# A change to a kernel

A Trainium2 kernel in Tile for eight cores. Each change is traced through the code before it is run; then its result is given, and at the end why.

## The inputs

From the reference program:

~~~python
D_MODEL = 2048
BATCH = 1
SEQ = 512
DEPTH = 1
N_META = 16
MIX_WIDTH = D_MODEL
SSM_WIDTH = MIX_WIDTH // 2
ATTN_WIDTH = MIX_WIDTH - SSM_WIDTH
SSM_GROUP_CH = 16
SSM_GROUPS = SSM_WIDTH // SSM_GROUP_CH
SSM_STATE = 64
ATTN_HEAD_DIM = 64
ATTN_HEADS = ATTN_WIDTH // ATTN_HEAD_DIM
Q_BLOCK = 128
D_FF = (11 * D_MODEL) // 4
CONV_W = 3
IN_PROJ = SSM_WIDTH + 3 * ATTN_WIDTH
RMS_EPS = 1e-6
DT_MIN = 1e-3
DT_MAX = 1e-1
kernel_name = "hymba_s5_stickbreak_convffn"
_first_inputs = setup_float32
_narrow_inputs = setup_float32
~~~

The reference program's inputs, by name, type and shape, before any split over the cores:

~~~text
x: bfloat16 [1, 512, 2048]
meta_tokens: bfloat16 [16, 2048]
norm_mix_g: bfloat16 [1, 2048]
w_in: bfloat16 [1, 2048, 4096]
ssm_lambda_re: bfloat16 [1, 64, 64]
ssm_lambda_im: bfloat16 [1, 64, 64]
ssm_log_dt: bfloat16 [1, 64]
ssm_b_re: bfloat16 [1, 64, 64, 16]
ssm_b_im: bfloat16 [1, 64, 64, 16]
ssm_c_re: bfloat16 [1, 64, 16, 64]
ssm_c_im: bfloat16 [1, 64, 16, 64]
ssm_d: bfloat16 [1, 64, 16]
w_glu: bfloat16 [1, 1024, 1024]
b_glu: bfloat16 [1, 1024]
g_ssm_out: bfloat16 [1, 1024]
g_attn_out: bfloat16 [1, 1024]
w_out: bfloat16 [1, 2048, 2048]
norm_ffn_g: bfloat16 [1, 2048]
w_up: bfloat16 [1, 2048, 11264]
conv_w: bfloat16 [1, 3, 11264]
conv_b: bfloat16 [1, 11264]
w_down: bfloat16 [1, 5632, 2048]
norm_final_g: bfloat16 [2048]
~~~

## The kernel

This version passes the check below. Parts that the changes do not touch are left out, as marked.

~~~python
import math
import numpy as np
import concourse.bass as bass
from concourse import mybir
ACT = mybir.ActivationFunctionType
OP = mybir.AluOpType
F32 = mybir.dt.float32
BF = mybir.dt.bfloat16
ds = bass.ds
DUMP = None
EPS = 1e-6
NT = 528
# ... lines 13 to 15 left out
    sp = {k: (None, W8, None) for k in ("ssm_lambda_re", "ssm_lambda_im", "ssm_d")}
    sp["ssm_log_dt"] = (None, W8)
    for k in ("ssm_b_re", "ssm_b_im", "ssm_c_re", "ssm_c_im"):
        sp[k] = (None, W8, None, None)
    for k in ("w_glu", "w_out", "w_down"):
        sp[k] = (None, None, W8)
    for k in ("b_glu", "g_ssm_out", "g_attn_out", "norm_ffn_g"):
        sp[k] = (None, W8)
# ... lines 24 to 26 left out
C_ID, C_TRI, C_NID, C_CV, C_KV, C_END = 0, 128, 256, 384, 450, 467
# ... lines 28 to 37 left out
KT = [(0, 16), (16, 128), (144, 128), (272, 128), (400, 128)]
PARTS = {
    "A": [(0, 14, 2, "E"), (0, 16, 256, ""), (1, 16, 256, ""), (2, 144, 128, "")],
    "B": [(0, 272, 256, ""), (1, 272, 256, ""), (2, 272, 256, ""), (3, 272, 256, ""), (4, 400, 128, "")],
}
TURN = 6.283185
# ... lines 44 to 47 left out
def body(tc, ins, outs):
    nc = tc.nc
    out = outs[0]
    V, S, G, T = nc.vector, nc.scalar, nc.gpsimd, nc.tensor
    GROUPS = [list(range(8))]
    def dump(name, ap, dt=F32):
        if DUMP is None:
            return
        d = nc.dram_tensor("dump_" + name, list(ap.shape), dt)
        nc.sync.dma_start(out=d[:], in_=ap)
        DUMP.append((name, "dump_" + name))
    ctab_d = nc.inline_tensor(const_table(), name="ctab")
    chain = []
    def load(dst, src, depth=3):
        d = nc.sync.dma_start(out=dst, in_=src)
        if len(chain) >= depth:
            tc.add_manual_dep(d.ins, chain[-depth].ins.name,
                              mybir.DependencyInfo(mybir.DependencyClass.Sync, mybir.DependencyReason.DATA), reason="pace the loads")
        chain.append(d)
        return d
    with (
        tc.tile_pool(name="per", bufs=1) as P0,
        tc.psum_pool(name="ps", bufs=8) as PS,
    ):
        def bank(dt=F32):
            return PS.tile([128, 512 if dt == F32 else 1024], dt, name="bank", tag="bank")
        def pt(pool, shape, dt, name, tag=None):
            return pool.tile(shape, dt, name=name, tag=tag or name)
        cb = pt(P0, [128, C_END], BF, "cb")
        identb = cb[:, C_ID:C_ID + 128]
# ... lines 78 to 80 left out
        ones = pt(P0, [128, 128], F32, "ones")
        noneb = pt(P0, [128, 128], BF, "noneb")
        mhalf = pt(P0, [128, 1], F32, "mhalf")
        hpi = pt(P0, [128, 1], F32, "hpi")
        warm = pt(P0, [128, 1], F32, "warm")
        mh = mhalf[:]
        prm = pt(P0, [128, 45], F32, "prm")
        gmix, bglu, gssm, gatt, gffn = prm[:, 0:16], prm[:, 40:41], prm[:, 41:42], prm[:, 42:43], prm[:, 43:45]
        wglu = pt(P0, [128, 8, 128], BF, "wglu")
        wout = pt(P0, [128, 16, 256], BF, "wout")
        wupa = pt(P0, [128, 16, 2, 256], BF, "wupa")
        wupb = pt(P0, [128, 16, 2, 448], BF, "wupb")
        ht = pt(P0, [128, 5, 256], F32, "ht")
        xT = [pt(P0, [128, 8, 264], BF, f"xT{c}") for c in range(4)]
        xTv = [t[:, :, 0:256].rearrange("p r (k t) -> p r k t", k=4) for t in xT]
        hgA = [xT[0][:, :, 0:258], xT[1][:, :, 0:258]]
        hgB = [xT[2][:, :, 0:256], xT[3][:, :, 0:256]]
        stF = pt(P0, [128, 8, 5], F32, "stF")
        cw = pt(P0, [128, 6, 8], F32, "cw")
        def rstd_cols(tot, n, pool, name, ncol):
            r = pt(pool, [128, ncol], F32, name)
            V.tensor_scalar(r[:], tot, n, EPS, OP.mult, OP.add)
            G.tensor_tensor(r[:], r[:], mh.to_broadcast([128, ncol]), OP.pow)
            return r
# ... lines 105 to 122 left out
        def total(src, ncol, pool, name):
            t = pt(pool, [128, ncol], F32, name)
            V.tensor_reduce(t[:], src[:].rearrange("p r t -> p t r"), mybir.AxisListType.X, OP.add)
            return t
# ... lines 127 to 136 left out
        mix_ctx = tc.tile_pool(name="mix", bufs=1)
        PM = mix_ctx.__enter__()
        Yg = [pt(PM, [128, 8, 4, 66], BF, f"Yg{h}") for h in range(2)]
        YsA = pt(PM, [128, 8, 258], BF, "YsA")
        YsB = pt(PM, [128, 8, 256], BF, "YsB")
        YaA = pt(PM, [128, 8, 258], BF, "YaA")
        YaB = pt(PM, [128, 8, 256], BF, "YaB")
        stS = pt(PM, [128, 8, 5], F32, "stS")
        stA = pt(PM, [128, 8, 3], F32, "stA")
# ... lines 146 to 152 stand in the diff
        xtok = pt(PM, [128, 5, 256], BF, "xtok")
        Z = pt(PM, [128, 8, 240], BF, "Z")
        M1 = pt(PM, [128, 8, 128], BF, "M1")
        Dd = pt(PM, [128, 8, 128], BF, "Dd")
        M2x = pt(PM, [128, 8, 192], BF, "M2x")
        M3 = pt(PM, [128, 8, 9, 16], BF, "M3")
        M3s = pt(PM, [128, 8, 8, 16], BF, "M3s")
        SIN = pt(PM, [128, 8, 66], F32, "SIN")
        COS = pt(PM, [128, 8, 66], F32, "COS")
        SINs = pt(PM, [128, 8, 66], F32, "SINs")
        r8 = pt(PM, [128, 8, 66], F32, "r8")
        early_ctx = tc.tile_pool(name="early", bufs=1, side="right", reuse_waits="tile")
        PE_ = early_ctx.__enter__()
# ... lines 166 to 173 stand in the diff
                sem = sems.pop(0)
                inc = cc.remote_dma_broadcast_einops(dst, src, remote_sem=sem, repeat=pattern)
                cc.wait_inc(sem, inc, acquire=[dst])
            xs = pt(PE_, [80, 2048], BF, "xs")
            nc.sync.dma_start(out=cb[:], in_=ctab_d[:, :])
            nc.sync.dma_start(out=xs[0:64, :], in_=ins["x"][0])
            nc.sync.dma_start(out=xs[64:80, :], in_=ins["meta_tokens"][:, :])
            pr = pt(PE_, [32, 128], BF, "pr")
            pr3 = pt(PE_, [8, 128], BF, "pr3")
# ... lines 183 to 193 stand in the diff
            win = {}
            def load_win(blk, gate=None):
                win[blk] = PE_.tile([128, 16, 128], BF, name=f"win{blk}", tag=f"win{blk % 3}")
                if gate is not None:
                    V.tensor_copy(win[blk][0:1, 0:16:8, 0:1], gate)
                for hf in range(2):
                    load(win[blk][:, hf * 8:hf * 8 + 8, :], wv[:, hf * 8:hf * 8 + 8, ds(pid * 128 + blk * 1024, 128)], 8)
            load_win(0)
            Bh = pt(PE_, [128, 2, 8, 16], BF, "Bh")
# ... lines 203 to 206 left out
                nc.sync.dma_start(out=Cn[:, ri], in_=ins[nm][0].rearrange("g h p -> (g h) p").unsqueeze(1).to_broadcast([128, 2, 64]))
            mo = pt(PE_, [2, 256], BF, "mo")
            V.memset(onesb[:], 1.0)
            V.memset(ones[:], 1.0)
# ... lines 211 to 234 stand in the diff
                return pt(PP, list(shape), F32, f"sm{n_[0]}")[:]
            def tt(a, b, op, o=None):
                o = sm() if o is None else o
# ... lines 238 to 242 left out
                return o
            def stt(a, s, b, op0, op1, o=None):
                o = sm() if o is None else o
# ... lines 246 to 253 stand in the diff
            x1 = tt(lr, dl, OP.mult)
            kv = cb[:, C_KV:C_KV + 17]
            bk = lambda a: a.unsqueeze(2).to_broadcast([128, 8, 17])
            kvb = kv.unsqueeze(1).to_broadcast([128, 8, 17])
            def round_off(a, shape):
                r, f, m = sm(shape), sm(shape), sm(shape)
                V.tensor_scalar(r, a, MAGIC, MAGIC, OP.add, OP.subtract)
                V.tensor_tensor(f, a, r, OP.subtract)
# ... lines 262 to 292 stand in the diff
            V.tensor_tensor(xk, bk(x1), kvb, OP.mult)
            mag = sm((128, 8, 17))
            S.activation(mag, xk, ACT.Exp)
            tnh = sm()
# ... lines 297 to 312 stand in the diff
            V.scalar_tensor_tensor(angm, angf, -1.0, angf, OP.mult, OP.max)
            s1 = sm(); S.activation(s1, thf, ACT.Sin, scale=TURN)
            s2 = sm(); S.activation(s2, thf, ACT.Sin, scale=TURN / 2)
# ... lines 316 to 340 left out
            ar, ai, nai = (sm((128, 8, 17)) for _ in range(3))
            V.tensor_tensor(ar, ck, mag, OP.mult)
            V.tensor_tensor(ai, sk, mag, OP.mult)
            V.tensor_scalar(nai, ai, -1.0, None, OP.mult)
# ... lines 345 to 358 stand in the diff
                T.transpose(b[:, 0:128], Cn[:, ri].rearrange("p d s -> p (d s)"), identb)
                t = pt(PP, [128, 8, 16], F32, f"Pc{ri}")
                S.copy(t[:].rearrange("p g h -> p (g h)"), b[:, 0:128])
                Pc.append(t)
            Q1, Q2 = sm((128, 8, 9)), sm((128, 8, 9))
            V.tensor_copy(Q1[0:64], ar[0:64, :, 0:9])
# ... lines 365 to 387 stand in the diff
                for g in range(4):
                    for j in range(8):
                        T.matmul(b[:, g * 66:g * 66 + 66], lhsT=Z[:, hf * 4 + g, 112 - 16 * j:240 - 16 * j], rhs=uph[:, j, :],
                                 start=(j == 0), stop=(j == 7), skip_group_check=True)
                S.copy(U[:, hf * 4:hf * 4 + 4, :].rearrange("p g c -> p (g c)"), b[:, 0:264])
# ... lines 393 to 401 stand in the diff
                load(wout[:, hf * 8:hf * 8 + 8, :], ins["w_out"][0, hf * 1024:hf * 1024 + 1024, :].rearrange("(k p) c -> p k c", p=128))
            nc.sync.dma_start(out=mo[:], in_=ins["meta_tokens"][14:16, ds(pid * 256, 256)])
            nc.sync.dma_start(out=pr2[0:1, :], in_=ins["b_glu"][:, :])
# ... lines 405 to 409 left out
            for gv in range(2):
                o = pid * 704 + gv * 5632
                nc.sync.dma_start(out=cr[gv * 4:gv * 4 + 3, :], in_=ins["conv_w"][0, :, ds(o, 704)])
# ... lines 413 to 425 stand in the diff
                bS.append((bs, bx))
                for g in range(4):
# ... lines 428 to 437 stand in the diff
            for hf in range(2):
                bs, bx = bS[hf]
                sl = slice(hf * 4, hf * 4 + 4)
                fl = lambda t: t[:, sl, :].rearrange("p g c -> p (g c)")
                V.tensor_tensor(fl(Gr), bs[:, 0:264], fl(COS), OP.mult)
                V.tensor_tensor(fl(t2), bx[:, 0:264], fl(SINs), OP.mult)
# ... lines 444 to 450 stand in the diff
                    gg = hf * 4 + g
                    for j in range(8):
                        T.matmul(b[:, g * 128 + 16 * j:g * 128 + 128],
# ... lines 454 to 463 stand in the diff
                    T.matmul(by[:, o:o + 66], lhsT=Dd[:, g0 + g, :], rhs=U[:, g0 + g, :], start=True, stop=False, skip_group_check=True)
# ... lines 465 to 481 stand in the diff
                for i in range(4):
                    for g in range(8):
                        T.matmul(b[:, i * 66:i * 66 + 66], lhsT=Z[:, hf * 4 + i, 112 - 16 * g:240 - 16 * g], rhs=yb[:, g, :],
# ... lines 485 to 495 stand in the diff
                T.transpose(b[:, 8 + i * 8:16 + i * 8], cr[:, i * 128:i * 128 + 128], identb[0:8, 0:8])
            T.transpose(b[:, 48:52], crh[:], identb[0:4, 0:4])
            V.tensor_copy(prm[:, 40:45], b[:, 0:5])
# ... lines 499 to 541 stand in the diff
                    hi, tt_, q0, n, kw, k0, diag = st[(nm, i, e)]
                    pb = bank()
                    for h in range(2):
                        o = h * n
                        T.matmul(pb[0:kw, o:o + n], lhsT=nidb[0:kw, 0:kw], rhs=tt_[0:kw, h, :], start=True, stop=False, skip_group_check=True)
                        later = [] if e else [p for p in PARTS[nm] if p[0] > i]
                        T.matmul(pb[0:kw, o:o + n], lhsT=trib[0:kw, 0:kw], rhs=hi[0:kw, h, :], start=False, stop=not later, skip_group_check=True)
                        for x, (i2, q2, n2, _) in enumerate(later):
                            d = q2 - q0
                            T.matmul(pb[0:kw, o + d:o + n], lhsT=noneb[:, 0:kw], rhs=st[(nm, i2, "")][0][:, h, :], start=False,
                                     stop=(x == len(later) - 1), skip_group_check=True)
                    wt = pt(PT, [128, 2, n], BF, f"wt{nm}{i}{e}")
                    S.activation(wt[0:kw].rearrange("p h n -> p (h n)"), pb[0:kw, 0:2 * n], ACT.Exp)
                    if diag:
                        w = min(n, 128)
# ... lines 557 to 563 stand in the diff
                for grp in ([w for w in wts[nm] if w[5]], [w for w in wts[nm] if not w[5]]):
                    for x, (wt, i, q0, n, kw, e) in enumerate(grp):
                        for h in range(2):
                            T.matmul(ob[:, q0 - c0:q0 - c0 + n], lhsT=vpad[0:kw, i, h, :], rhs=wt[0:kw, h, :],
                                     start=(x == 0 and h == 0), stop=(x == len(grp) - 1 and h == 1), skip_group_check=True)
                send = pt(PT, [128, nq], BF, "asend" + nm)
                V.tensor_scalar(send[:], ob[:, 0:nq], gatt, None, OP.mult)
                sqa = pt(PT, [128, nq], BF, "sqa" + nm)
# ... lines 572 to 589 stand in the diff
            sq = pt(PT, [128, NT], BF, "sqs")
            for hf in range(2):
                b = bank()
                for r in range(8):
                    T.matmul(b[:, 0:264], lhsT=wglu[:, r, :], rhs=Yg[hf][:, r, :, :], start=(r == 0), stop=(r == 7))
                isl = slice(hf * 4, hf * 4 + 4)
                S.activation(th[:, isl, :].rearrange("p i c -> p (i c)"), b[:, 0:264], ACT.Tanh, bias=bgh[:], scale=0.5)
# ... lines 597 to 609 stand in the diff
            hb = pt(PT, [128, 5, 256], BF, "hb")
            hj = pt(PT, [128, 256], BF, "hj")
            stf = pt(PT, [128, 5], F32, "stf")
            V.memset(stf[:], 1.0)
            def wo(j, base, Y):
                t0, w, hf, o, _ = TILES[j]
                b = bank()
# ... lines 617 to 649 stand in the diff
                        T.transpose(bt[m][:, o:o + w], hb[0:w, j, m * 128:m * 128 + 128], identb[0:w, 0:w])
                hx = pt(PT, [128, 2, n], BF, "hx" + nm)
                if hf == 1:
                    bcast(stF[:], stf[:], "R p f -> S p R f")
# ... lines 654 to 661 stand in the diff
              tc.tile_pool(name="ffw", bufs=2, reuse_waits="tile") as PW):
            ffn(nc, tc, ins, out, pt, PF, PW, bank, load, hgA, hgB, stF, ht, cw, wupa, wupb, identb, mh,
                total, rstd_cols, rows_from_cols, GROUPS, dump)
def ffn(nc, tc, ins, out, pt, PF, PW, bank, load, hgA, hgB, stF, ht, cw, wupa, wupb, identb, mh,
        total, rstd_cols, rows_from_cols, GROUPS, dump):
    V, S, G, T = nc.vector, nc.scalar, nc.gpsimd, nc.tensor
    HALF = ((hgA, 0, 258), (hgB, 258, 256))
    tot = total(stF, 5, PF, "totF")
    rF = rstd_cols(tot[:], 1.0 / 2048, PF, "rF", 5)
    ag = [pt(PF, [128, 8, 512], BF, f"ag{i}") for i in range(5)]
    agh = pt(PF, [64, 8, 512], BF, "agh")
    ah = pt(PF, [128, 4, 512], BF, "ah")
    fo = [pt(PF, [128, 8, 256], BF, f"fo{t}") for t in range(4)]
    fs = [pt(PF, [128, 8, (1, 1, 1, 2)[t]], F32, f"fs{t}") for t in range(4)]
    wd = pt(PF, [128, 8, 5, 256], BF, "wd")
    wdh = pt(PF, [128, 4, 256], BF, "wdh")
    wuph = pt(PF, [128, 16, 2, 64], BF, "wuph")
    for c in range(2):
        G.tensor_copy(wuph[:, c * 8:c * 8 + 8], wupb[:, c * 8:c * 8 + 8, :, 384:448])
    wdv = ins["w_down"][0].rearrange("(r x) c -> r x c", r=8)
    gfb = pt(PF, [128, 256], BF, "gfb")
    V.tensor_copy(wd[0:1, 0, 0, 0:1], ht[0:1, 4, 0:1])
    for r in range(8):
        load(wd[:, r], wdv[r, 0:640, :].rearrange("(i p) c -> p i c", p=128))
    load(wdh[0:64], wdv[0:8:2, 640:704, :].rearrange("r p c -> p r c"))
    load(wdh[64:128], wdv[1:8:2, 640:704, :].rearrange("r p c -> p r c"))
    load(gfb[:], ins["norm_final_g"][:].partition_broadcast(128))
    with tc.collective(
        replica_groups=GROUPS,
        shared_outs=[t[:] for t in (agh, *ag, *fo, *fs)],
        sems=15,
    ) as cc:
        sems = list(cc.sems)
# ... lines 695 to 716 left out
        def send(dst, src):
            sem = sems.pop(0)
            inc = cc.remote_dma_broadcast_einops(dst, src, remote_sem=sem, repeat="R p f -> S p R f")
            cc.wait_inc(sem, inc, acquire=[dst])
        def tile_lhs(i, gv):
            if i < 2:
                return lambda k: wupa[:, k, gv, i * 128:i * 128 + 128]
            return lambda k: wupb[:, k, gv, i * 128 - 256:i * 128 - 128]
        def full_tile(i):
            bg = up_mms(tile_lhs(i, 0))
            bv = up_mms(tile_lhs(i, 1))
            zg = up_evac(bg, "g")
            cg = conv(zg, lambda t: cw[:, i, t:t + 1], "g")
            sg = PW.tile([128, 512], BF, name="sg", tag="sg")
# ... lines 731 to 753 left out
        def down(t, parts, c0=0, cw_=256, last=False):
# ... lines 755 to 763 left out
        def sums(t):
            sem = sems.pop(0)
            inc = cc.remote_dma_broadcast_einops(fs[t][:], fq[t][:], remote_sem=sem, repeat="R p f -> S p R f")
            cc.wait_inc(sem, inc, acquire=[fs[t][:]])
        def evac(t, c0=0, cw_=256):
            b = fb[t + (c0 > 0)]
            fx = PW.tile([128, 256], BF, name="fx", tag="fx")
            jk = PW.tile([128, 256], BF, name="jk", tag="jk")
            fh = PW.tile([128, 256], F32, name="fh", tag="fh")
            h = int(c0 > 0)
            V.tensor_tensor(fh[:, 0:cw_], b[:, 0:cw_], ht[:, 1 + t, c0:c0 + cw_], OP.add)
            S.activation(jk[:, 0:cw_], fh[:, 0:cw_], ACT.Square, accum_out=fq[t][:, h:h + 1])
            V.tensor_tensor(fx[:, 0:cw_], fh[:, 0:cw_], gfb[:, c0:c0 + cw_], OP.mult)
            if c0 + cw_ == 256:
                sums(t)
            sem = sems.pop(0)
            dst = fo[t][:, :, c0:c0 + cw_]
            inc = cc.remote_dma_broadcast_einops(dst, fx[:, 0:cw_], remote_sem=sem, repeat="R p f -> S p R f")
            cc.wait_inc(sem, inc, acquire=[dst])
# ... lines 783 to 812 left out
~~~

## The check

Each version is built for the chip and then run in the instruction-level simulator with its race detector on. The run must end, and the outputs must be finite and agree with the reference within bounds. A version can fail by a data race, a semaphore race, a deadlock, NaN or inf, wrong values, a read of memory that it has not written, or a refusal by the build. The simulator fills memory that was never written with NaN and refuses most reads of bytes that still belong to an earlier tile. Tile gives a tile its slot at its first write; tiles of one tag take their slots in the order in which the code first writes them, while other ready work may be reordered; a deadlock over slots is found when the kernel is built.

## Change 1, to the kernel above

~~~diff
--- before.py
+++ after.py
@@ -146,7 +146,11 @@
         stB = pt(PM, [128, 8, 2], F32, "stB")
         uT = pt(PM, [128, NT], BF, "uT")
         kT = pt(PM, [128, NT], BF, "kT")
-        qz = pt(PM, [128, 2, NT], BF, "qz")
+        qs = pt(PM, [128, NT], BF, "qs")
+        R = pt(PM, [128, NT], F32, "R")
+        rg = pt(PM, [64, 8], F32, "rg")
+        rK = pt(PM, [128, 2, 5], F32, "rK")
+        sgn = pt(PM, [128, 1], F32, "sgn")
         vT = pt(PM, [128, NT], BF, "vT")
         vpad = pt(PM, [128, 5, 2, 128], BF, "vpad")
         U = pt(PM, [128, 8, 66], BF, "U")
@@ -166,8 +170,8 @@
         xr = pt(PE_, [64, 8, 256], BF, "xr")
         with tc.collective(
             replica_groups=GROUPS,
-            shared_outs=[t[:] for t in (*xT, xr, *Yg, YsA, YsB, YaA, YaB, stS, stA, stB, stF)],
-            sems=19,
+            shared_outs=[t[:] for t in (*xT, rg, xr, *Yg, YsA, YsB, YaA, YaB, stS, stA, stB, stF)],
+            sems=20,
         ) as cc:
             sems = list(cc.sems)
             def bcast(dst, src, pattern):
@@ -183,11 +187,11 @@
             pr2 = pt(PE_, [5, 128], BF, "pr2")
             raw = pt(PE_, [128, 8], BF, "raw")
             dup = lambda src, n, w: src.unsqueeze(1).to_broadcast([8, n, w])
+            nc.scalar.dma_start(out=pr[0:16, :], in_=ins["norm_mix_g"][0, :].rearrange("(k p) -> k p", p=128))
             nc.scalar.dma_start(out=raw[:], in_=ins["ssm_log_dt"][0].partition_broadcast(128))
-            nc.scalar.dma_start(out=pr[16:24, :].rearrange("g (d p) -> g d p", d=2), in_=dup(ins["ssm_lambda_re"][0], 2, 64))
             G.memset(mh, -0.5)
+            G.dma_start(out=pr[16:24, :].rearrange("g (d p) -> g d p", d=2), in_=dup(ins["ssm_lambda_re"][0], 2, 64))
             G.dma_start(out=pr[24:32, :].rearrange("g (d p) -> g d p", d=2), in_=dup(ins["ssm_lambda_im"][0], 2, 64))
-            G.dma_start(out=pr[0:16, :], in_=ins["norm_mix_g"][0, :].rearrange("(k p) -> k p", p=128))
             G.dma_start(out=pr3[:].rearrange("g (d h) -> g d h", d=8), in_=dup(ins["ssm_d"][0], 8, 16))
             pid = nc.sync.partition_id()
             wv = ins["w_in"][0].rearrange("(k p) c -> p k c", p=128)
@@ -211,24 +215,28 @@
             V.memset(noneb[:], -1.0)
             V.memset(hpi[:], math.pi / 2)
             V.memset(Z[:], 0.0)
-            V.memset(qz[:], 0.0)
+            V.memset(sgn[0:64], TURN)
+            V.memset(sgn[64:128], -TURN)
             V.memset(vpad[:], 0.0)
             prep_ctx = tc.tile_pool(name="prep", bufs=1, side="right", reuse_waits="tile")
             PP = prep_ctx.__enter__()
             Bz = pt(PP, [128, 8, 15, 16], BF, "Bz")
             V.memset(Bz[:], 0.0)
             S.activation(warm[:], hpi[:], ACT.Exp)
-            ssq = pt(PE_, [80, 2], F32, "ssq")
-            xn = pt(PE_, [80, 2048], BF, "xn")
+            ssq = pt(PE_, [80, 1], F32, "ssq")
+            xj = pt(PE_, [80, 2048], BF, "xj")
             r1 = pt(PE_, [80, 1], F32, "r1")
-            S.activation(xn[:, 0:1024], xs[:, 0:1024], ACT.Square, accum_out=ssq[:, 0:1])
+            dl = pt(PE_, [128, 8], F32, "dl")[:]
+            S.activation(dl, raw[:], ACT.Exp)
+            S.activation(xj[:], xs[:], ACT.Square, accum_out=ssq[:])
+            def spin(n):
+                b = bank()
+                for _ in range(n):
+                    T.matmul(b[:], lhsT=identb, rhs=Z[:, 0:4, :].rearrange("p a b -> p (a b)")[:, 0:512], start=True, stop=True)
+            spin(4)
             b = b0 = bank(BF)
             T.transpose(b[:, 0:32], pr[:], identb[0:32, 0:32])
             T.transpose(b[:, 32:40], pr3[:], identb[0:8, 0:8])
-            V.scalar_tensor_tensor(xn[:, 1024:2048], xs[:, 1024:2048], 1.0, xs[:, 1024:2048], OP.mult, OP.mult, accum_out=ssq[:, 1:2])
-            V.tensor_tensor(r1[:], ssq[:, 0:1], ssq[:, 1:2], OP.add)
-            V.tensor_scalar(r1[:], r1[:], 1.0 / 2048, EPS, OP.mult, OP.add)
-            G.tensor_tensor(r1[:], r1[:], mh[0:80], OP.pow)
             n_ = [0]
             def sm(shape=(128, 8)):
                 n_[0] += 1
@@ -246,8 +254,20 @@
                 V.scalar_tensor_tensor(o, a, s, b, op0, op1)
                 return o
             V.tensor_copy(prm[:, 0:32], b[:, 0:32])
-            dl = sm()
-            S.activation(dl, raw[:], ACT.Exp)
+            xq = [pt(PE_, [128, 4, 80], BF, f"xq{c}") for c in range(4)]
+            xb = []
+            for c in range(4):
+                b = bank(BF)
+                xb.append(b)
+                for kk in range(4):
+                    T.transpose(b[:, kk * 80:kk * 80 + 80], xs[:, c * 512 + kk * 128:c * 512 + kk * 128 + 128], identb[0:80, 0:80])
+            spin(3)
+            def x_send(c):
+                V.tensor_tensor(xq[c][:], xb[c][:, 0:320].rearrange("p (k t) -> p k t", k=4),
+                                gmix[:, c * 4:c * 4 + 4].unsqueeze(2).to_broadcast([128, 4, 80]), OP.mult)
+                bcast(xTv[c], xq[c][:, :, 0:64], "R p k t -> S p R k t")
+            x_send(0)
+            x_send(1)
             lr0, li = prm[:, 16:24], prm[:, 24:32]
             lr = sm()
             V.tensor_scalar(lr, lr0, -1e-4, None, OP.min)
@@ -262,31 +282,20 @@
                 return f, m
             tht = stt(li, 1.0 / (2 * math.pi), dl, OP.mult, OP.mult)
             thf, _ = round_off(tht, (128, 8))
-            xq = [pt(PE_, [128, 4, 80], BF, f"xq{c}") for c in range(4)]
-            xb = {}
-            def x_scale(c):
-                V.tensor_scalar(xn[:, c * 512:(c + 1) * 512], xs[:, c * 512:(c + 1) * 512], r1[:], None, OP.mult)
-                b = xb[c] = bank(BF)
-                for kk in range(4):
-                    k = c * 4 + kk
-                    T.transpose(b[:, kk * 80:kk * 80 + 80], xn[:, k * 128:k * 128 + 128], identb[0:80, 0:80])
-            def x_send(c):
-                V.tensor_tensor(xq[c][:], xb[c][:, 0:320].rearrange("p (k t) -> p k t", k=4),
-                                gmix[:, c * 4:c * 4 + 4].unsqueeze(2).to_broadcast([128, 4, 80]), OP.mult)
-                bcast(xTv[c], xq[c][:, :, 0:64], "R p k t -> S p R k t")
-            x_scale(0)
-            x_scale(1)
-            x_send(0)
-            x_scale(2)
-            x_send(1)
-            x_scale(3)
+            V.tensor_scalar(r1[:], ssq[:], 1.0 / 2048, EPS, OP.mult, OP.add)
+            G.tensor_tensor(r1[:], r1[:], mh[0:80], OP.pow)
+            bcast(rg[:], r1[0:64], "R p f -> S p (R f)")
             x_send(2)
             x_send(3)
-            sem = sems.pop(0)
-            inc = cc.remote_dma_broadcast_einops(xr[:], xs[0:64, :], remote_sem=sem, rearrange="R p (S c) -> S p R c")
-            cc.wait_inc(sem, inc, acquire=[xr[:]])
-            load_win(2, xq[3][0:1, 0, 0:2].unsqueeze(2))
+            load_win(2, xq[1][0:1, 0, 0:2].unsqueeze(2))
             load_win(1)
+            def proj(blk, bs=None, ks=range(16)):
+                bx, bm = bs or (bank(), bank())
+                for k in ks:
+                    T.matmul(bx[:], lhsT=win[blk][:, k, :], rhs=xTv[k // 4][:, :, k % 4, :], start=(k == 0), stop=(k == 15))
+                    T.matmul(bm[:, 0:16], lhsT=win[blk][:, k, :], rhs=xq[k // 4][:, k % 4, 64:80], start=(k == 0), stop=(k == 15))
+                return bx, bm
+            ub = proj(0, None, range(8))
             V.tensor_copy(Z[:, :, 112:128], identb.rearrange("p (g h) -> p g h", g=8))
             V.tensor_copy(prm[:, 32:40], b0[:, 32:40])
             xk = sm((128, 8, 17))
@@ -297,16 +306,22 @@
             S.activation(tnh, x1, ACT.Tanh, scale=0.5)
             phi = pt(PP, [128, 8, 66], F32, "phi")
             phr = pt(PP, [128, 8, 66], F32, "phr")
+            dgm = pt(PE_, [80, 16], F32, "dgm")
+            dgr = pt(PE_, [64, 8, 64], F32, "dgr")
+            V.tensor_scalar(dgm[:], identb[0:80, 64:80], r1[:], None, OP.mult)
+            G.tensor_copy(Bh[64:128, 0], Bh[0:64, 1])
+            G.tensor_copy(Bh[64:128, 1], Bh[0:64, 0])
+            G.tensor_tensor(dgr[:], identb[0:64, 0:64].unsqueeze(1).to_broadcast([64, 8, 64]),
+                            rg[:].unsqueeze(2).to_broadcast([64, 8, 64]), OP.mult)
             G.tensor_tensor(phi[:], thf.unsqueeze(2).to_broadcast([128, 8, 66]),
                             cb[:, C_CV:C_CV + 66].unsqueeze(1).to_broadcast([128, 8, 66]), OP.mult)
             G.tensor_scalar(phr[:], phi[:], MAGIC, MAGIC, OP.add, OP.subtract)
             G.tensor_tensor(phi[:], phi[:], phr[:], OP.subtract)
-            G.tensor_copy(Bh[64:128, 0], Bh[0:64, 1])
-            G.tensor_copy(Bh[64:128, 1], Bh[0:64, 0])
             G.tensor_copy(r8[:], mag[:, :, 8:9].to_broadcast([128, 8, 66]))
             G.memset(r8[:, :, 0:1], 0.0)
-            for g in range(8):
-                G.tensor_scalar(Dd[:, g, :], identb, prm[:, 32 + g:33 + g], None, OP.mult)
+            G.tensor_copy(rK[0:16, 0, 0:1], r1[64:80])
+            G.tensor_copy(rK[0:64, 0, 1:5], rg[:, 0:8:2])
+            G.tensor_copy(rK[64:128, 0, 1:5], rg[:, 1:8:2])
             ang = sm((128, 8, 17))
             V.tensor_tensor(ang, bk(thf), kvb, OP.mult)
             angf, angm = round_off(ang, (128, 8, 17))
@@ -345,14 +360,6 @@
             R2 = sm((128, 8, 8))
             V.tensor_copy(R2[0:64], nai[0:64, :, 9:17])
             V.tensor_copy(R2[64:128], ai[64:128, :, 9:17])
-            Wf = pt(PP, [128, 8, 9, 16], F32, "Wf")
-            Wt = pt(PP, [128, 8, 9, 16], F32, "Wt")
-            M2b = pt(PP, [128, 8, 8, 16], BF, "M2b")
-            b4 = lambda a: a.unsqueeze(2).to_broadcast([128, 8, 8, 16])
-            q4 = lambda a: a.unsqueeze(3).to_broadcast([128, 8, 8, 16])
-            V.tensor_tensor(Wf[:, :, 0:8, :], b4(Bst), q4(ar[:, :, 9:17]), OP.mult)
-            V.tensor_tensor(Wt[:, :, 0:8, :], b4(Bsw), q4(R2), OP.mult)
-            V.tensor_tensor(M2b[:], Wf[:, :, 0:8, :], Wt[:, :, 0:8, :], OP.add)
             Pc = []
             for ri in range(2):
                 b = bank(BF)
@@ -365,23 +372,31 @@
             V.tensor_copy(Q1[64:128], nai[64:128, :, 0:9])
             V.tensor_copy(Q2[0:64], nai[0:64, :, 0:9])
             V.tensor_scalar(Q2[64:128], ar[64:128, :, 0:9], -1.0, None, OP.mult)
+            Wf = pt(PP, [128, 8, 9, 16], F32, "Wf")
+            Wt = pt(PP, [128, 8, 9, 16], F32, "Wt")
+            Wt3 = pt(PP, [128, 8, 9, 16], F32, "Wt3")
+            M2b = pt(PP, [128, 8, 8, 16], BF, "M2b")
+            b4 = lambda a: a.unsqueeze(2).to_broadcast([128, 8, 8, 16])
+            q4 = lambda a: a.unsqueeze(3).to_broadcast([128, 8, 8, 16])
+            V.tensor_tensor(Wf[:, :, 0:8, :], b4(Bst), q4(ar[:, :, 9:17]), OP.mult)
+            G.tensor_tensor(Wt[:, :, 0:8, :], b4(Bsw), q4(R2), OP.mult)
             bg = lambda a: a[:].unsqueeze(2).to_broadcast([128, 8, 9, 16])
             bq = lambda a: a.unsqueeze(3).to_broadcast([128, 8, 9, 16])
+            G.tensor_tensor(Wt3[:], bg(Pc[1]), bq(Q2), OP.mult)
+            V.tensor_tensor(M2b[:], Wf[:, :, 0:8, :], Wt[:, :, 0:8, :], OP.add)
             V.tensor_tensor(Wf[:], bg(Pc[0]), bq(Q1), OP.mult)
-            V.tensor_tensor(Wt[:], bg(Pc[1]), bq(Q2), OP.mult)
-            V.tensor_tensor(M3[:], Wf[:], Wt[:], OP.add)
+            V.tensor_tensor(M3[:], Wf[:], Wt3[:], OP.add)
             V.tensor_copy(M3s[0:64], M3[64:128, :, 1:9])
             V.tensor_scalar(M3s[64:128], M3[0:64, :, 1:9], -1.0, None, OP.mult)
-            def proj(blk, bs=None, ks=range(16)):
-                bx, bm = bs or (bank(), bank())
-                for k in ks:
-                    T.matmul(bx[:], lhsT=win[blk][:, k, :], rhs=xTv[k // 4][:, :, k % 4, :], start=(k == 0), stop=(k == 15))
-                    T.matmul(bm[:, 0:16], lhsT=win[blk][:, k, :], rhs=xq[k // 4][:, k % 4, 64:80], start=(k == 0), stop=(k == 15))
-                return bx, bm
-            def evac(bs, dst):
-                S.copy(dst[:, 0:16], bs[1][:, 0:16])
-                S.copy(dst[:, 16:NT], bs[0][:])
-            evac(proj(0), uT)
+            proj(0, ub, range(8, 12))
+            bR, bRm = bank(), bank()
+            T.matmul(bR[:], lhsT=ones[0:64, :], rhs=dgr[:].rearrange("p r t -> p (r t)"), start=True, stop=True)
+            T.matmul(bRm[:, 0:16], lhsT=ones[0:80, :], rhs=dgm[:], start=True, stop=True)
+            S.copy(R[:, 16:NT], bR[:])
+            S.copy(R[:, 0:16], bRm[:, 0:16])
+            proj(0, ub, range(12, 16))
+            V.tensor_tensor(uT[:, 0:16], ub[1][:, 0:16], R[:, 0:16], OP.mult)
+            V.tensor_tensor(uT[:, 16:NT], ub[0][:], R[:, 16:NT], OP.mult)
             uph = uT[:].rearrange("p (c j) -> p j c", j=8)
             for hf in range(2):
                 b = bank()
@@ -393,9 +408,10 @@
             S.activation(phr[:], phi[:], ACT.Abs)
             S.activation(SIN[:], phi[:], ACT.Sin, scale=TURN)
             S.activation(COS[:], phr[:], ACT.Sin, scale=-TURN, bias=hpi[:])
-            S.copy(SINs[0:64], SIN[0:64])
-            S.activation(SINs[64:128], SIN[64:128], ACT.Copy, scale=-1.0)
-            S.activation(warm[:], hpi[:], ACT.Gelu_apprx_tanh)
+            S.activation(SINs[:], phi[:], ACT.Sin, scale=sgn[:])
+            for g in range(8):
+                S.activation(Dd[:, g, :], identb, ACT.Copy, scale=prm[:, 32 + g:33 + g])
+            S.activation(warm[:], hpi[:], ACT.Softplus)
             load_win(3)
             load(wglu[:], ins["w_glu"][0].rearrange("(k p) c -> p k c", p=128))
             for hf in range(2):
@@ -413,13 +429,25 @@
                 nc.sync.dma_start(out=cr[gv * 4 + 3:gv * 4 + 4, :], in_=ins["conv_b"][:, ds(o, 704)])
                 nc.sync.dma_start(out=crh[0:3, gv * 64:gv * 64 + 64], in_=ins["conv_w"][0, :, ds(o + 640, 64)])
                 nc.sync.dma_start(out=crh[3:4, gv * 64:gv * 64 + 64], in_=ins["conv_b"][:, ds(o + 640, 64)])
+            att_ctx = tc.tile_pool(name="att", bufs=1)
+            PT = att_ctx.__enter__()
+            wu = ins["w_up"][0].rearrange("(k p) c -> p k c", p=128)
+            for k in range(0, 16, 4):
+                for gv in range(2):
+                    load(wupa[:, k:k + 4, gv, :], wu[:, k:k + 4, ds(pid * 704 + gv * 5632, 256)], 2)
+            for k in range(0, 16, 2):
+                for gv in range(2):
+                    load(wupb[:, k:k + 2, gv, :], wu[:, k:k + 2, ds(pid * 704 + gv * 5632 + 256, 448)], 2)
+            def mm_k(ks, kb=None):
+                return proj(2, kb, ks)
+            kb = mm_k(range(8))
             b = bank(BF)
             for g in range(8):
                 T.transpose(b[:, g * 128:g * 128 + 128], M2b[:, g].rearrange("p j h -> p (j h)"), identb)
             bv = b[:].rearrange("p (g s) -> p g s", g=8)
             S.copy(M2x[:, :, 0:128], bv)
-            S.copy(M2x[:, :, 128:192], bv[:, :, 0:64])
-            kb = proj(2, None, range(8))
+            V.tensor_copy(M2x[:, :, 128:192], bv[:, :, 0:64])
+            mm_k(range(8, 16), kb)
             bS = []
             for hf in range(2):
                 bs, bx = bank(), bank()
@@ -428,10 +456,11 @@
                     gg = hf * 4 + g
                     T.matmul(bs[:, g * 66:g * 66 + 66], lhsT=M2x[:, gg, 0:128], rhs=U[:, gg, :], start=True, stop=True)
                     T.matmul(bx[:, g * 66:g * 66 + 66], lhsT=M2x[:, gg, 64:192], rhs=U[:, gg, :], start=True, stop=True)
-            evac(proj(2, kb, range(8, 16)), kT)
+            S.copy(kT[:, 0:16], kb[1][:, 0:16])
+            S.copy(kT[:, 16:NT], kb[0][:])
             yb = pt(PP, [128, 8, 66], BF, "yb")
-            Gr = pt(PP, [128, 8, 66], F32, "Gr", "phi")
-            t2 = pt(PP, [128, 8, 66], F32, "t2", "phr")
+            Gr = pt(PP, [128, 8, 66], F32, "Gr")
+            t2 = pt(PP, [128, 8, 66], F32, "t2")
             gs = pt(PP, [128, 8, 66], F32, "gs")
             Ab = pt(PP, [128, 8, 66], BF, "Ab")
             Bb = pt(PP, [128, 8, 66], BF, "Bb")
@@ -444,7 +473,31 @@
                 V.tensor_tensor(fl(Gr), fl(Gr), fl(t2), OP.add)
                 V.tensor_tensor_scan(fl(gs), fl(r8), fl(Gr), 0.0, OP.mult, OP.add)
                 V.tensor_tensor(fl(Ab), fl(gs), fl(COS), OP.mult)
-                V.tensor_tensor(fl(Bb), fl(gs), fl(SIN), OP.mult)
+                G.tensor_tensor(fl(Bb), fl(gs), fl(SIN), OP.mult)
+            qb = proj(1)
+            V.scalar_tensor_tensor(qs[:, 0:16], qb[1][:, 0:16], 0.125, R[:, 0:16], OP.mult, OP.mult)
+            V.scalar_tensor_tensor(qs[:, 16:NT], qb[0][:], 0.125, R[:, 16:NT], OP.mult, OP.mult)
+            V.tensor_scalar(rK[:, 1], rK[:, 0], -1.0, None, OP.mult)
+            st = {}
+            def att_z(nm, sel):
+                for (i, q0, n, e) in [PARTS[nm][x] for x in sel]:
+                    k0, kw = KT[i]
+                    zz = bank()
+                    for h in range(2):
+                        hs = slice(h * 64, h * 64 + 64)
+                        T.matmul(zz[0:kw, h * n:h * n + n], lhsT=kT[hs, k0:k0 + kw], rhs=qs[hs, q0:q0 + n], start=True, stop=True)
+                    z = zz[0:kw, 0:2 * n]
+                    hi = pt(PT, [128, 2, n], BF, f"hi{nm}{i}{e}")
+                    tt_ = pt(PT, [128, 2, n], BF, f"tt{nm}{i}{e}")
+                    S.activation(hi[0:kw].rearrange("p h n -> p (h n)"), z, ACT.Softplus, scale=rK[0:kw, 0, i:i + 1])
+                    S.activation(tt_[0:kw].rearrange("p h n -> p (h n)"), z, ACT.Softplus, scale=rK[0:kw, 1, i:i + 1])
+                    diag = q0 - k0 < kw
+                    if diag:
+                        w = min(n, 128)
+                        G.affine_select(out=hi[0:kw, :, 0:w], in_=hi[0:kw, :, 0:w], pattern=[[0, 2], [1, w]], compare_op=OP.is_gt,
+                                        fill=0.0, base=q0 - k0, channel_multiplier=-1)
+                    st[(nm, i, e)] = (hi, tt_, q0, n, kw, k0, diag)
+            att_z("A", range(4))
             for hf in range(2):
                 b = bank()
                 for g in range(4):
@@ -454,10 +507,12 @@
                                  lhsT=Bz[:, gg, 7 - j:15 - j, :].rearrange("p a h -> p (a h)"),
                                  rhs=M3[:, gg, 0:8 - j, :].rearrange("p a h -> p (a h)"),
                                  start=(j == 0), stop=(j == 7), skip_group_check=True)
-                S.copy(M1[:, hf * 4:hf * 4 + 4, :].rearrange("p g s -> p (g s)"), b[:])
-            qb = proj(1, None, range(8))
+                V.tensor_copy(M1[:, hf * 4:hf * 4 + 4, :].rearrange("p g s -> p (g s)"), b[:])
+            att_z("B", range(5))
+            yps = []
             for hf in range(2):
                 by = bank()
+                yps.append(by)
                 g0 = hf * 4
                 for g in range(4):
                     o = g * 66
@@ -465,17 +520,13 @@
                     T.matmul(by[:, o + 1:o + 66], lhsT=M3[:, g0 + g, 1:9, :], rhs=Ab[:, g0 + g, 0:65], start=False, stop=False, skip_group_check=True)
                     T.matmul(by[:, o + 1:o + 66], lhsT=M3s[:, g0 + g, :, :], rhs=Bb[:, g0 + g, 0:65], start=False, stop=False, skip_group_check=True)
                     T.matmul(by[:, o:o + 66], lhsT=M1[:, g0 + g, :], rhs=U[:, g0 + g, :], start=False, stop=True, skip_group_check=True)
-                S.activation(yb[:, g0:g0 + 4, :].rearrange("p g c -> p (g c)"), by[:, 0:264], ACT.Gelu_apprx_tanh)
-            proj(1, qb, range(8, 16))
-            qs = pt(PP, [128, NT], BF, "qs")
-            S.activation(qs[:, 0:16], qb[1][:, 0:16], ACT.Copy, scale=0.125)
-            S.activation(qs[:, 16:NT], qb[0][:], ACT.Copy, scale=0.125)
-            for hd in range(2):
-                q = slice(hd * 64, hd * 64 + 64)
-                V.tensor_copy(qz[q, hd, :], qs[q, :])
-            dump("yb", yb[:], BF)
-            vb = proj(3, None, range(8))
-            S.activation(warm[:], hpi[:], ACT.Softplus)
+            S.activation(warm[:], hpi[:], ACT.Gelu_apprx_tanh)
+            for hf in range(2):
+                S.activation(yb[:, hf * 4:hf * 4 + 4, :].rearrange("p g c -> p (g c)"), yps[hf][:, 0:264], ACT.Gelu_apprx_tanh)
+            S.activation(warm[:], hpi[:], ACT.Exp)
+            vb = proj(3)
+            V.tensor_copy(vT[:, 0:16], vb[1][:, 0:16])
+            V.tensor_copy(vT[:, 16:NT], vb[0][:])
             yo = [pt(PM, [128, 4, 66], BF, f"yo{h}") for h in range(2)]
             for hf in range(2):
                 b = bank()
@@ -485,11 +536,6 @@
                                  start=(g == 0), stop=(g == 7), skip_group_check=True)
                 V.tensor_copy(yo[hf][:].rearrange("p i c -> p (i c)"), b[:, 0:264])
                 bcast(Yg[hf][:], yo[hf][:], "R p i c -> S p R i c")
-            evac(proj(3, vb, range(8, 16)), vT)
-            dump("uT", uT[:], BF)
-            dump("U", U[:], BF)
-            dump("kT", kT[:], BF)
-            dump("qz", qz[:], BF)
             b = bank(BF)
             T.transpose(b[:, 0:5], pr2[:], identb[0:5, 0:5])
             for i in range(5):
@@ -499,43 +545,13 @@
             V.tensor_copy(cw[:].rearrange("p a b -> p (a b)")[:, 0:44], b[:, 8:52])
             bgh = pt(PM, [128, 1], F32, "bgh")
             V.tensor_scalar(bgh[:], bglu, 0.5, None, OP.mult)
-            wu = ins["w_up"][0].rearrange("(k p) c -> p k c", p=128)
-            for k in range(0, 16, 4):
-                for gv in range(2):
-                    load(wupa[:, k:k + 4, gv, :], wu[:, k:k + 4, ds(pid * 704 + gv * 5632, 256)])
-            for k in range(0, 16, 2):
-                for gv in range(2):
-                    load(wupb[:, k:k + 2, gv, :], wu[:, k:k + 2, ds(pid * 704 + gv * 5632 + 256, 448)])
             for h in range(2):
                 G.tensor_copy(xtok[h * 64:h * 64 + 64, 1:5, :], xr[:, h:8:2, :])
             G.tensor_copy(xtok[0:2, 0, :], mo[:])
             prep_ctx.__exit__(None, None, None)
             early_ctx.__exit__(None, None, None)
-            att_ctx = tc.tile_pool(name="att", bufs=1, side="right", reuse_waits="tile")
-            PT = att_ctx.__enter__()
-            st, zb = {}, {}
-            def att_z(nm):
-                for (i, q0, n, e) in PARTS[nm]:
-                    k0, kw = KT[i]
-                    zz = zb[nm, i, e] = bank()
-                    for h in range(2):
-                        T.matmul(zz[0:kw, h * n:h * n + n], lhsT=kT[:, k0:k0 + kw], rhs=qz[:, h, q0:q0 + n], start=True, stop=True)
-                    att_s(nm, i, q0, n, e)
-            def att_s(nm, i, q0, n, e):
-                k0, kw = KT[i]
-                z = zb[nm, i, e][0:kw, 0:2 * n]
-                sp = pt(PT, [128, 512], F32, "sp", f"sp{len(st) % 3}")[:, 0:2 * n]
-                hi = pt(PT, [128, 2, n], BF, f"hi{nm}{i}{e}")
-                tt_ = pt(PT, [128, 2, n], BF, f"tt{nm}{i}{e}")
-                S.activation(sp[0:kw], z, ACT.Softplus)
-                V.tensor_tensor(tt_[0:kw].rearrange("p h n -> p (h n)"), sp[0:kw], z, OP.subtract)
-                G.tensor_copy(hi[0:kw].rearrange("p h n -> p (h n)"), sp[0:kw])
-                diag = q0 - k0 < kw
-                if diag:
-                    w = min(n, 128)
-                    G.affine_select(out=hi[0:kw, :, 0:w], in_=hi[0:kw, :, 0:w], pattern=[[0, 2], [1, w]], compare_op=OP.is_gt,
-                                    fill=0.0, base=q0 - k0, channel_multiplier=-1)
-                st[(nm, i, e)] = (hi, tt_, q0, n, kw, k0, diag)
+            at2_ctx = tc.tile_pool(name="at2", bufs=1, side="right", reuse_waits="tile")
+            PT = at2_ctx.__enter__()
             wts = {"A": [], "B": []}
             def att_p(nm):
                 for (i, q0, n, e) in PARTS[nm]:
@@ -557,7 +573,6 @@
                         G.affine_select(out=wt[0:kw, :, 0:w], in_=wt[0:kw, :, 0:w], pattern=[[0, 2], [1, w]], compare_op=OP.is_gt,
                                         fill=0.0, base=q0 - k0, channel_multiplier=-1)
                     wts[nm].append((wt, i, q0, n, kw, e))
-            obs = {}
             def att_o(nm):
                 c0, nq = (14, 258) if nm == "A" else (272, 256)
                 ob = bank()
@@ -572,18 +587,22 @@
                 S.activation(sqa[:], ob[:, 0:nq], ACT.Square)
                 Ya, stt_ = (YaA, stA) if nm == "A" else (YaB, stB)
                 bcast(Ya[:], send[:], "R p f -> S p R f")
+                return sqa
+            def att_st(nm, sqa):
+                c0 = 14 if nm == "A" else 272
                 sc = col_stats(PT, "sc" + nm, [sqa], T0[0:3] if nm == "A" else T0[3:5], c0)
-                bcast(stt_[:], sc[:], "R p f -> S p R f")
-                dump("asend" + nm, send[:], BF)
-            att_z("A")
-            att_z("B")
+                bcast((stA if nm == "A" else stB)[:], sc[:], "R p f -> S p R f")
+            att_p("A")
             b = bank(BF)
             for i, (k0, kw) in enumerate(KT):
                 T.transpose(b[0:kw, i * 128:i * 128 + 128], vT[:, k0:k0 + kw], identb)
             for h in range(2):
                 c = slice(h * 64, h * 64 + 64)
-                V.tensor_copy(vpad[0:16, 0, h, c], b[0:16, c])
-                V.tensor_copy(vpad[:, 1:5, h, c], b[:, 128:640].rearrange("p (k c) -> p k c", k=4)[:, :, c])
+                V.tensor_scalar(vpad[0:16, 0, h, c], b[0:16, c], rK[0:16, 0, 0:1], None, OP.mult)
+                V.tensor_tensor(vpad[:, 1:5, h, c], b[:, 128:640].rearrange("p (k c) -> p k c", k=4)[:, :, c],
+                                rK[:, 0, 1:5].unsqueeze(2).to_broadcast([128, 4, 64]), OP.mult)
+            att_p("B")
+            sqA = att_o("A")
             th = pt(PT, [128, 8, 66], F32, "th")
             yg2 = pt(PT, [128, NT], F32, "yg2")
             ysend = pt(PT, [128, NT], BF, "ysend")
@@ -597,13 +616,14 @@
                 V.scalar_tensor_tensor(
                     yg2[:].rearrange("p (c i) -> p i c", i=8)[:, isl, :], th[:, isl, :], 1.0, yo[hf][:], OP.add, OP.mult)
             V.tensor_scalar(ysend[:], yg2[:], 0.5, gssm, OP.mult, OP.mult)
-            dump("ysend", ysend[:], BF)
+            att_st("A", sqA)
             bcast(YsA[:], ysend[:, 14:272], "R p f -> S p R f")
+            S.activation(sq[:], yg2[:], ACT.Square, scale=0.5)
+            sqB = att_o("B")
             bcast(YsB[:], ysend[:, 272:528], "R p f -> S p R f")
-            S.activation(sq[:], yg2[:], ACT.Square, scale=0.5)
-            att_p("A")
             sts = col_stats(PT, "sts", [sq], T0, 0)
             bcast(stS[:], sts[:], "R p f -> S p R f")
+            att_st("B", sqB)
             TILES = [(14, 2, 0, 0, 0), (16, 128, 0, 2, 1), (144, 128, 0, 130, 2), (272, 128, 1, 0, 0), (400, 128, 1, 128, 1)]
             Ysb, Yab = (YsA, YsB), (YaA, YaB)
             hp = pt(PT, [128, 5, 256], F32, "hp")
@@ -617,33 +637,25 @@
                 for r in range(8):
                     T.matmul(b[0:w, 0:256], lhsT=Y[hf][:, r, o:o + w], rhs=wout[:, base + r, :], start=(r == 0), stop=(r == 7))
                 return b[0:w, 0:256]
+            stats = {}
+            def stat(src, ncol, nm):
+                t = total(src, ncol, PT, "tot" + nm)
+                stats[nm] = rstd_cols(t[:], 1.0 / 1024, PT, "r" + nm, ncol)
+            def wo_att(j):
+                w, hf, c = TILES[j][1], TILES[j][2], TILES[j][4]
+                b = wo(j, 8, Yab)
+                r = stats["AB"[hf]]
+                V.scalar_tensor_tensor(hp[0:w, j, :], b, r[0:w, c:c + 1], xtok[0:w, j, :], OP.mult, OP.add)
             def wo_ssm(j):
                 w = TILES[j][1]
                 b = wo(j, 0, Ysb)
-                V.scalar_tensor_tensor(hp[0:w, j, :], b, rS[0:w, j:j + 1], xtok[0:w, j, :], OP.mult, OP.add)
-            att_p("B")
-            att_o("A")
-            totS = total(stS, 5, PT, "totS")
-            rS = rstd_cols(totS[:], 1.0 / 1024, PT, "rS", 5)
-            wo_ssm(1)
-            wo_ssm(2)
-            att_o("B")
-            wo_ssm(3)
-            wo_ssm(4)
-            wo_ssm(0)
-            for hf, tiles in ((0, (1, 2, 0)), (1, (3, 4))):
-                st_, nm, hg = ((stA, "A", hgA), (stB, "B", hgB))[hf]
+                V.scalar_tensor_tensor(ht[0:w, j, :], b, stats["S"][0:w, j:j + 1], hp[0:w, j, :], OP.mult, OP.add)
+                V.tensor_copy(hb[0:w, j, :], ht[0:w, j, :])
+                S.activation(hj[0:w, :], ht[0:w, j, :], ACT.Square, accum_out=stf[0:w, j:j + 1])
+            def h_out(hf, tiles):
+                nm, hg = (("A", hgA), ("B", hgB))[hf]
                 n = (258, 256)[hf]
-                ncol = (3, 2)[hf]
-                tot = total(st_, ncol, PT, "tot" + nm)
-                rA = rstd_cols(tot[:], 1.0 / 1024, PT, "r" + nm, ncol)
                 bt = [bank(BF), bank(BF)]
-                for j in tiles:
-                    t0, w, _, o, c = TILES[j]
-                    b = wo(j, 8, Yab)
-                    V.scalar_tensor_tensor(ht[0:w, j, :], b, rA[0:w, c:c + 1], hp[0:w, j, :], OP.mult, OP.add)
-                    V.tensor_copy(hb[0:w, j, :], ht[0:w, j, :])
-                    S.activation(hj[0:w, :], ht[0:w, j, :], ACT.Square, accum_out=stf[0:w, j:j + 1])
                 for j in tiles:
                     t0, w, _, o, c = TILES[j]
                     for m in range(2):
@@ -654,8 +666,24 @@
                 for m in range(2):
                     S.activation(hx[:, m, :], bt[m][:, 0:n], ACT.Copy, scale=gffn[:, m:m + 1])
                     bcast(hg[m], hx[:, m, :], "R p f -> S p R f")
+            stat(stA, 3, "A")
+            wo_att(1)
+            wo_att(2)
+            wo_att(0)
+            stat(stS, 5, "S")
+            wo_ssm(1)
+            wo_ssm(2)
+            wo_ssm(0)
+            stat(stB, 2, "B")
+            wo_att(3)
+            h_out(0, (1, 2, 0))
+            wo_att(4)
+            wo_ssm(3)
+            wo_ssm(4)
+            h_out(1, (3, 4))
             dump("ht", ht[:], F32)
             S.activation(warm[:], hpi[:], ACT.Silu)
+            at2_ctx.__exit__(None, None, None)
             att_ctx.__exit__(None, None, None)
         mix_ctx.__exit__(None, None, None)
         with (tc.tile_pool(name="ffn", bufs=1, reuse_waits="tile") as PF,
~~~

### Trace

1. The diff, hunk by hunk.
   - Tiles: `qz` goes; `qs`, `R`, `rg`, `rK`, `sgn` join pool `mix`.
   - Collective: `rg` joins `shared_outs`, `sems` goes from 19 to 20.
   - Startup DMAs: `pr[0:16]` and `pr[16:24]` change queue.
   - Statistics: `ssq` has one column, `xj` replaces `xn`, `dl` moves earlier, `spin` matmuls are added.
   - x path: raw `xs` is transposed into four banks `xb` and sent; `r1` comes later and is broadcast to `rg`. The three lines that send `xr` are removed.
   - Diagonals `dgm`, `dgr`; copies into `rK`; `Dd` moves to ScalarE.
   - M2/M3: new `Wt3`, some products move to GpSimd; projection 0 is split and scaled by `R`.
   - `att` opens earlier, on the left; `wupa` and `wupb` loads move earlier with depth 2.
   - `att_z` uses 64-row slices of `kT` and `qs`, with two Softplus calls.
   - Tail: `vpad` is scaled by `rK`; the output projections and sends are reordered; `at2` opens on the right.

2. Is the algebra of the late norm sound? x is sent raw times `gmix`, and each projected column must then be multiplied by its token's r. `dgr` on partition p, rank r, column t is identity(p,t) times `rg[p,r]`, so `ones[0:64].T @ dgr` gives r of token 64r+t on every partition. `dgm` takes `identb[0:80, 64:80]`: rows 0-63 are zero, and rows 64-79 carry `r1` of the meta tokens. `R[:, 0:16]` and `R[:, 16:NT]` are therefore complete. u and q take R as a column factor, k takes its factor as a Softplus scale per key partition, and v takes it in `vpad`. This closes.

3. Softplus pair. Before, `tt_ = softplus(z) - z`, which is softplus(-z). Now `rK[..., 1, i]` is the negated factor and gives the same. `SINs` with `scale=sgn[:]` is +TURN for 0-63 and -TURN for 64-127, the signs of the removed copies. This closes.

4. Who writes `rK`, shape [128, 2, 5], before each read? The writes are `rK[0:16, 0, 0:1]` from `r1[64:80]`, `rK[0:64, 0, 1:5]` from `rg[:, 0:8:2]` and `rK[64:128, 0, 1:5]` from `rg[:, 1:8:2]`. For i=1 the keys are real tokens 0..127, ranks 0 and 1; for i=2, ranks 2 and 3; for i=4, ranks 6 and 7. The values are right. Next, `V.tensor_scalar(rK[:, 1], rK[:, 0], -1.0, None, OP.mult)` reads all 128 partitions and five columns. Partitions 16..127 of column 0 have no writer, and no memset names the new tile. The instruction therefore reads 112 never-written fp32 words. The results go to `rK[16:128, 1, 0]`, while the users for i=0 take `rK[0:16, ...]`, so this NaN does not spread, but the read itself is of unwritten memory.

5. Semaphores and sends. After the change the sends are: four `x_send`, `rg`, two `Yg`, `send` A and B, `stA` and `stB`, `YsA` and `YsB`, `stS`, `stF`, and four `hg`. That makes 4+1+2+2+2+2+1+1+4 = 19. Before, the same list without `rg` and with `xr` was also 19, matching `sems=19`. The new constant is 20, so one semaphore is never popped. Which send is missing? The removed lines are `inc = cc.remote_dma_broadcast_einops(xr[:], xs[0:64, :], ...)` together with its `sems.pop(0)` and `cc.wait_inc(sem, inc, acquire=[xr[:]])`. No added line sends to `xr`, and the old total of 19 is fully accounted for by printed sends, so the left-out lines hold no second one.

6. Is `xr` still read? `G.tensor_copy(xtok[h * 64:h * 64 + 64, 1:5, :], xr[:, h:8:2, :])` stands unchanged. At h=0 it reads ranks 0, 2, 4, 6 on 64 partitions; at h=1 it reads 1, 3, 5, 7. Together they cover all 8 x 256 elements, none written. `xr` is listed in `shared_outs`, which names memory but stores no value. `xtok` rows 1-4 then enter `wo_att` as the residual, go on to `hp` and `ht`, and from there to the output. Unlike step 4, this reaches every result.

7. Could anything else supply `xr`? `xT` holds transposed x times `gmix` under another name; of x, `xs` holds only the core's own 64 tokens. Neither is copied into `xr`. The finding stands on every schedule.

8. `att_z` PSUM use. For h=0 the operands start at partition 0 and for h=1 at partition 64, so K=64 puts the two matmuls in different row tiles. Both write `zz`, one bank: for A, i=1, columns 0..255 and 256..511. The Trainium skill's PSUM page says that two TensorE writes from different row tiles into one bank × quadrant can collide. The Tile description leaves such writes in queue order only. The old `qz` used all 128 rows for each head and avoided this. It is a real hazard on the chip; whether the check reports it does not follow from the printed code. In program order it comes after the `rK` read of step 4, although that read waits only on `rK`.

9. Banks. `spin(4)` takes one, `b0` one, `xb` four, the second `spin` one, `ub` two: nine first writes against eight slots. The first spin bank has no reader and frees after its own matmuls, so no cycle forms. Later, `kb` with the M2b bank and `bS` makes 2+1+4 = 7. `yps` holds two until the Gelu calls, and `vb` follows. This closes.

10. Window slots. `load_win(3)` shares tag `win0` with block 0, and projection 0 ends with `proj(0, ub, range(12, 16))` before it. The gate `xq[1]` is written by `x_send(1)`, earlier than `load_win(2, ...)`. This closes.

11. Space. Growth is about 1.1 KB in `mix`, 2.1 KB in `early`, 7.8 KB in `prep` (`Wt3`, separate `Gr` and `t2`, less `qs`) and 14.4 KB for `att` while both right pools are open. If every tag is reserved at once, the printed tiles come to roughly 224 KB plus the `sm` tiles, above 208 KiB (212,992 bytes) or so. Some tiles are in left-out lines and the reservation rule behind `reuse_waits="tile"` is not printed, so no exact total can be formed; a refusal for space stays a risk.

12. Operand legality. Added GpSimd work reads `identb`, `rg`, `r1`, `Bsw`, `R2`, `Pc`, `Q2`, `gs`, `SIN`, none of them PSUM. VectorE reads of `ub`, `qb`, `vb` and `by` pair one PSUM operand with SBUF ones. This closes.

13. Weighing. Two reads of unwritten bytes are certain: part of `rK`, then all of `xr`, and the latter feeds the residual. The row-tile bank conflict and the space total are less certain. If the unwritten read were let through as data, NaN would follow in the output. The forecast is a failure by reading memory that was never written.

Verdict before the run: it reads memory that it has not written, or goes out of bounds (chance of passing: 3 in 100).

### Result

The version was refused by the build.

~~~text
ValueError: Not enough space for pool "prep" with 42.71875 kb per partition, max_allocated=0 in MemoryType.SB. There was 36.125 kb per partition left
Pool allocated at kernel.py:222
~~~

## Why change 1 failed

Another version passed the same check. Against the failing version (the hunks that bear on the fault; 4 others are left out):

~~~diff
--- before.py
+++ after.py
@@ -89,7 +89,7 @@
         wglu = pt(P0, [128, 8, 128], BF, "wglu")
         wout = pt(P0, [128, 16, 256], BF, "wout")
         wupa = pt(P0, [128, 16, 2, 256], BF, "wupa")
-        wupb = pt(P0, [128, 16, 2, 448], BF, "wupb")
+        wupb = [pt(P0, [128, 8, 2, 448], BF, "wupb0"), None]
         ht = pt(P0, [128, 5, 256], F32, "ht")
         xT = [pt(P0, [128, 8, 264], BF, f"xT{c}") for c in range(4)]
         xTv = [t[:, :, 0:256].rearrange("p r (k t) -> p r k t", k=4) for t in xT]
@@ -146,7 +146,7 @@
         stB = pt(PM, [128, 8, 2], F32, "stB")
         uT = pt(PM, [128, NT], BF, "uT")
         kT = pt(PM, [128, NT], BF, "kT")
-        qs = pt(PM, [128, NT], BF, "qs")
+        qz = pt(PM, [128, 2, NT], BF, "qz")
         R = pt(PM, [128, NT], F32, "R")
         rg = pt(PM, [64, 8], F32, "rg")
         rK = pt(PM, [128, 2, 5], F32, "rK")
@@ -215,6 +215,8 @@
             V.memset(noneb[:], -1.0)
             V.memset(hpi[:], math.pi / 2)
             V.memset(Z[:], 0.0)
+            V.memset(rK[:], 0.0)
+            V.memset(qz[:], 0.0)
             V.memset(sgn[0:64], TURN)
             V.memset(sgn[64:128], -TURN)
             V.memset(vpad[:], 0.0)
@@ -224,11 +226,11 @@
             V.memset(Bz[:], 0.0)
             S.activation(warm[:], hpi[:], ACT.Exp)
             ssq = pt(PE_, [80, 1], F32, "ssq")
-            xj = pt(PE_, [80, 2048], BF, "xj")
+            xj = pt(PE_, [128, 16, 128], BF, "xj", "win2")
             r1 = pt(PE_, [80, 1], F32, "r1")
             dl = pt(PE_, [128, 8], F32, "dl")[:]
             S.activation(dl, raw[:], ACT.Exp)
-            S.activation(xj[:], xs[:], ACT.Square, accum_out=ssq[:])
+            S.activation(xj[0:80].rearrange("p k c -> p (k c)"), xs[:], ACT.Square, accum_out=ssq[:])
             def spin(n):
                 b = bank()
                 for _ in range(n):
@@ -386,6 +388,9 @@
             V.tensor_tensor(M2b[:], Wf[:, :, 0:8, :], Wt[:, :, 0:8, :], OP.add)
             V.tensor_tensor(Wf[:], bg(Pc[0]), bq(Q1), OP.mult)
             V.tensor_tensor(M3[:], Wf[:], Wt3[:], OP.add)
+            sem = sems.pop(0)
+            inc = cc.remote_dma_broadcast_einops(xr[:], xs[0:64, :], remote_sem=sem, rearrange="R p (S c) -> S p R c")
+            cc.wait_inc(sem, inc, acquire=[xr[:]])
             V.tensor_copy(M3s[0:64], M3[64:128, :, 1:9])
             V.tensor_scalar(M3s[64:128], M3[0:64, :, 1:9], -1.0, None, OP.mult)
             proj(0, ub, range(8, 12))
@@ -459,8 +466,8 @@
             S.copy(kT[:, 0:16], kb[1][:, 0:16])
             S.copy(kT[:, 16:NT], kb[0][:])
             yb = pt(PP, [128, 8, 66], BF, "yb")
-            Gr = pt(PP, [128, 8, 66], F32, "Gr")
-            t2 = pt(PP, [128, 8, 66], F32, "t2")
+            Gr = pt(PP, [128, 8, 66], F32, "Gr", "phi")
+            t2 = pt(PP, [128, 8, 66], F32, "t2", "phr")
             gs = pt(PP, [128, 8, 66], F32, "gs")
             Ab = pt(PP, [128, 8, 66], BF, "Ab")
             Bb = pt(PP, [128, 8, 66], BF, "Bb")
@@ -484,8 +493,7 @@
                     k0, kw = KT[i]
                     zz = bank()
                     for h in range(2):
-                        hs = slice(h * 64, h * 64 + 64)
-                        T.matmul(zz[0:kw, h * n:h * n + n], lhsT=kT[hs, k0:k0 + kw], rhs=qs[hs, q0:q0 + n], start=True, stop=True)
+                        T.matmul(zz[0:kw, h * n:h * n + n], lhsT=kT[:, k0:k0 + kw], rhs=qz[:, h, q0:q0 + n], start=True, stop=True)
                     z = zz[0:kw, 0:2 * n]
                     hi = pt(PT, [128, 2, n], BF, f"hi{nm}{i}{e}")
                     tt_ = pt(PT, [128, 2, n], BF, f"tt{nm}{i}{e}")
@@ -704,8 +712,12 @@
     wd = pt(PF, [128, 8, 5, 256], BF, "wd")
     wdh = pt(PF, [128, 4, 256], BF, "wdh")
     wuph = pt(PF, [128, 16, 2, 64], BF, "wuph")
+    wupb[1] = pt(PF, [128, 8, 2, 448], BF, "wupb1")
+    for k in range(0, 8, 4):
+        for gv in range(2):
+            load(wupb[1][:, k:k + 4, gv, :], wupb_src(8 + k, 4, gv))
     for c in range(2):
-        G.tensor_copy(wuph[:, c * 8:c * 8 + 8], wupb[:, c * 8:c * 8 + 8, :, 384:448])
+        G.tensor_copy(wuph[:, c * 8:c * 8 + 8], wupb[c][:, :, :, 384:448])
     wdv = ins["w_down"][0].rearrange("(r x) c -> r x c", r=8)
     gfb = pt(PF, [128, 256], BF, "gfb")
     V.tensor_copy(wd[0:1, 0, 0, 0:1], ht[0:1, 4, 0:1])
~~~

The build refuses pool `prep`: it needs 42.71875 KiB (43,744 bytes) and 36.125 KiB (36,992) is left, so it is 6,752 bytes short.

The change grows both sides of that comparison. In `prep`, `Wt3` adds 4,608 bytes, and `Gr` and `t2` lose the tags `"phi"` and `"phr"`, adding 4,224; `qs` (1,056) and `dl` (32) leave, a net +7,744. Beside it, `mix` grows by 1,184 bytes (`R`, `rg`, `rK`, `sgn`, and `qs` for `qz`) and `early` by 2,144 (`dgr`, `dgm`, `dl`), rounding each tile up to a multiple of 32 bytes. Of the 11,072 in total, about 4,320 was spare before.

The rule is 208 KiB usable per partition (Trainium skill, SBUF page), and the pool sizes come from the message. `att`, about 14,400 bytes, is not in the 36.125: printed tiles of the other three pools, rounded the same way, reach 173,632, leaving about 39,200, and with `att` as well at most about 24,800 would be left.

The repair cures it. Half of `wupb` moves to the later pool `PF` (14,336 bytes), `xj` shares `"win2"` (4,096), and `Gr`/`t2` take their tags back (4,224); `qz` costs 1,056. By this sum `prep` then fits with 14,848 spare, room for `att`.

On a chip. The build refuses this version, so no program exists and nothing reaches a chip.

The trace in hindsight. Step 11 went wrong. It had "above 208 KiB (212,992 bytes)" and still closed with "no exact total can be formed", and step 13 ranked the refusal below run-time faults, although a build refusal comes before any run.

A lower bound was enough. `per`, `mix` and `early` print 173,632 bytes; `prep` prints 34,464 in named tiles, nine (128, 8, 17) `sm` tiles (4,896) and `Q1`, `Q2`, `R2` (832): 40,192 against about 39,200, without `att`. Left-out tiles could only add.

Steps 4, 6 and 8 describe other faults in the code, none shown by a run. The passing version has none of the three: it adds `V.memset(rK[:], 0.0)`, restores the `xr` broadcast, and returns to full 128-row matmuls on `qz`. Step 12 has a slip that does not bear on the result: no VectorE instruction reads `by`, which ScalarE reads through `yps` in the Gelu calls, and `vb` is read by plain copies with no SBUF operand beside it.

To carry over. When a change adds tiles or drops shared tags in pools that are open together, add the printed tiles in bytes as a lower bound; if that already exceeds 208 KiB, forecast the build refusal ahead of any run-time fault.
